# A change to a kernel

A Trainium2 kernel in raw Bass. Each change is traced through the code before it is run; then its result is given, and at the end why.

## The inputs

From the reference program:

~~~python
D_MODEL = 1024
BATCH = 1
SEQ = 1024
DEPTH = 2
GRID_W = 64
CTX_LEN = 256
F32 = jnp.float32
ALPHA = (2.0 * DEPTH) ** 0.25
BETA = (8.0 * DEPTH) ** -0.25
LN_EPS = 1e-5
NORM_EPS = 1e-6
NEG = -1e30
GLA_HEADS = 4
GLA_DK = 64
GLA_DV = 128
GLA_RANK = 16
GLA_TAU = 16.0
GLA_CHUNK = 64
NA_HEADS = 8
NA_DH = 64
NA_KH = 8
NA_KW = 16
ML_HEADS = 4
ML_DQK = 64
ML_DV = 128
ML_CHUNK = 64
SW_HEADS = 8
SW_KV_HEADS = 2
SW_DH = 64
SW_WINDOW = 128
SW_BLOCK = 128
ROPE_BASE = 10000.0
GLA_W = GLA_HEADS * GLA_DV
NA_W = NA_HEADS * NA_DH
ML_W = ML_HEADS * ML_DV
SW_W = SW_HEADS * SW_DH
EVEN_SPLITS = (GLA_HEADS * GLA_DK, GLA_HEADS * GLA_DK, GLA_W, GLA_W, 2 * GLA_RANK, NA_W, NA_W, NA_W, NA_W)
ODD_SPLITS = (ML_HEADS * ML_DQK, ML_HEADS * ML_DQK, ML_W, ML_W, 4 * ML_HEADS, SW_W, SW_KV_HEADS * SW_DH, SW_KV_HEADS * SW_DH, SW_W)
EVEN_IN = sum(EVEN_SPLITS)
ODD_IN = sum(ODD_SPLITS)
EVEN_OUT = GLA_W + NA_W
ODD_OUT = ML_W + SW_W
N_EVEN = (DEPTH + 1) // 2
N_ODD = DEPTH // 2
def setup_inputs(seed: int = 0) -> dict:
    key = jax.random.key(seed)
    ks = jax.random.split(key, 20)
    def nrm(k, shape, scale):
        return jax.random.normal(k, shape, F32) * scale
    ml_base = jnp.stack([jnp.full((ML_HEADS,), -1.0, F32), jnp.linspace(3.0, 6.0, ML_HEADS, dtype=F32)])
    return {
        'x': nrm(ks[0], (BATCH, SEQ, D_MODEL), 1.0),
        'c': nrm(ks[1], (BATCH, D_MODEL), 1.0),
        'ctx': nrm(ks[2], (BATCH, CTX_LEN, D_MODEL), 1.0),
        'c_ctx': nrm(ks[3], (D_MODEL,), 1.0),
        'w_ada': nrm(ks[4], (DEPTH, D_MODEL, 3 * D_MODEL), 0.5 * D_MODEL ** -0.5),
        'b_ada': nrm(ks[5], (DEPTH, 3 * D_MODEL), 0.02),
        'ln_g': 1.0 + nrm(ks[6], (DEPTH, D_MODEL), 0.02),
        'ln_b': nrm(ks[7], (DEPTH, D_MODEL), 0.02),
        'w_in_even': nrm(ks[8], (N_EVEN, D_MODEL, EVEN_IN), D_MODEL ** -0.5),
        'w_out_even': nrm(ks[9], (N_EVEN, EVEN_OUT, D_MODEL), BETA * EVEN_OUT ** -0.5),
        'gla_gate_w': nrm(ks[10], (N_EVEN, 2, GLA_RANK, GLA_HEADS * GLA_DK), GLA_RANK ** -0.5),
        'gla_gate_b': 2.0 + nrm(ks[11], (N_EVEN, 2, GLA_HEADS * GLA_DK), 0.1),
        'gla_norm_g': 1.0 + nrm(ks[12], (N_EVEN, GLA_W), 0.02),
        'na_rpb': nrm(ks[13], (N_EVEN, NA_HEADS, 2 * NA_KH - 1, 2 * NA_KW - 1), 0.1),
        'w_in_odd': nrm(ks[14], (N_ODD, D_MODEL, ODD_IN), D_MODEL ** -0.5),
        'w_out_odd': nrm(ks[15], (N_ODD, ODD_OUT, D_MODEL), BETA * ODD_OUT ** -0.5),
        'ml_gate_b': ml_base[None, None] + nrm(ks[16], (N_ODD, 2, 2, ML_HEADS), 0.1),
        'ml_norm_g': 1.0 + nrm(ks[17], (N_ODD, ML_W), 0.02),
        'sw_sink': nrm(ks[18], (N_ODD, SW_HEADS), 0.5),
    }
def setup_inputs(seed=0):
    import zlib
    import numpy as np
    out = dict(_drawn_inputs(seed))
    spreads = {}
    factors = {'ctx': 3.936,
     'c_ctx': 3.433,
     'b_ada': 6.716,
     'gla_gate_w': 4.282,
     'gla_gate_b': 8.0,
     'gla_norm_g': 38.57,
     'na_rpb': 64.0,
     'ml_norm_g': 60.042,
     'sw_sink': 64.0}
    for name, (base, spread) in spreads.items():
        noise = np.random.default_rng([zlib.crc32(name.encode()), seed]).standard_normal(out[name].shape)
        drawn = base * np.exp(spread * noise) if base else spread * noise
        out[name] = jnp.asarray(drawn.astype(out[name].dtype))
    for name, factor in factors.items():
        out[name] = (out[name] * factor).astype(out[name].dtype)
    return out
~~~

## The kernel

This version passes the check below. Parts that the changes do not touch are left out, as marked.

~~~python
from collections import namedtuple
from contextlib import ExitStack
import numpy as np
import concourse.bass as bass
from concourse import mybir
ALU = mybir.AluOpType
ACT = mybir.ActivationFunctionType
AX_X = mybir.AxisListType.X
F32 = mybir.dt.float32
P = 128
D = 1024
KT = D // P
LAT = 1024
CTX = 256
T = CTX + LAT
NT = T // P
CT = CTX // P
# ... lines 18 to 25 left out
DH = 64
QSCALE = DH ** -0.5
# ... lines 28 to 44 left out
VG = 8 * 3 + CT
GATE_ROWS = 64
WBUFS = 5
CHUNKS_ALL = [(0, CTX), (CTX, 512), (CTX + 512, 512)]
CHUNKS_LAT = CHUNKS_ALL[1:]
LAST = CTX + 768
TAIL_ACT = 5
FAST = (((0, 256), (512, 256)), ((CTX, 192), (CTX + 384, 192)))
NORMS = ([(0, 512), (512, 512), (LAST, 256)], [(0, 0), (CTX, 384), (CTX + 384, 384), (LAST, 256)])
# ... lines 54 to 56 left out
                  ("reset", 512), ("mask", 3 * CHUNK)):
    CONST[_name] = (_off, _w)
    _off += _w
# ... lines 60 to 66 stand in the diff
GATES_AT = 2 * LAT
GATES_SUM_AT = GATES_AT + 32 * KT
TABLES_W = GATES_SUM_AT + P
# ... lines 70 to 103 left out
N_UNITS = (len(units_even(0)), len(units_odd(0)))
def early_gate(l, f):
    return l == 1 and f >= 4
# ... lines 107 to 111 left out
def scan_order(d):
    if d == 0:
        return list(range(NT))
# ... lines 115 to 121 stand in the diff
    slots, passed = (sum(s[0] == "gap" for s in main) if marked else len(main)), 0
    units, ropes = [], []
    for s in filler:
        if s[0] in BEHIND:
            ropes.append(s)
# ... lines 127 to 138 left out
    for s in main:
# ... lines 140 to 150 left out
        while done < passed * len(units) // slots:
            out += units[done]
            done += 1
            other = other if under_way() else 0
# ... lines 155 to 192 left out
def paced(l, ci, head, centre, square, scale, following=0.8):
# ... lines 194 to 200 left out
    for t0, n in chunks:
        bank, stage = Slot(), Slot()
        out += [("mm", kind, dest, t0, n, bank, stage, part) for part in range(4)]
        if dest in ("rq", "kk") and t0 >= CTX:
# ... lines 205 to 207 left out
    items = [(h, o, w) for h in range(2) for o, w, _ in unit.chunks] + [None]
# ... lines 209 to 211 left out
def attention(l, fills, others):
    units = [(j, i) for j in range(4) for i in range(N_UNITS[l])]
    steps, n, per = [], len(units), N_UNITS[l]
    def named(x):
        j, i = units[x]
        return ("att", l, j, i), unit_of(("att", l, j, i))
    for x in range(-2, n + 1):
        step = []
        turns = [("ptrans", *named(x), g) for g in range(len(turn_groups(named(x)[1])))] if 0 <= x < n else []
        if 0 <= x < n:
            step.append(("recip", *named(x)))
        new = named(x + 2) if x + 2 < n else None
        if new:
            step += [("scores", *new), ("top", *new, 0)]
        step += turns[:2]
        if new:
            step += [("top", *new, 1), ("exp", *new)]
        step += [("gap",)] + turns[2:] + [("gap",)]
        if 0 <= x - 1 < n:
            step.append(("pv", *named(x - 1)))
        steps.append(step)
    out, at = [], 0
    for j in range(4):
        last = j == 3
        to = len(steps) if last else (j + 1) * per - l
        weave = interleave if l else alternate
        out += weave([s for step in steps[at:to] for s in step], fills[j])
        at = to
        if not last:
            to = (j + 1) * per + 3
            out += weave([s for step in steps[at:to] for s in step], others[j])
            at = to
    return [("one_bank", l, True)] + out + [("one_bank", l, False)]
def scans(l, fills):
    steps = [dict(l=l, p=p, i=i, t=(scan_order(0)[i], scan_order(1)[i]), wanted=(l == 0 or i >= CT))
             for p in range(2) for i in range(NT)]
    for q in steps:
        q["second"] = q["t"][0] in scan_order(1)[:q["i"]]
        assert q["second"] == (q["t"][1] in scan_order(0)[:q["i"]])
        q["d"] = (0, 1) if q["t"][0] < q["t"][1] else (1, 0)
        q["t"] = tuple(sorted(q["t"]))
    out, main = [], []
    for x in range(2 * NT + 3):
        if x in (NT, NT + 3):
            out += interleave(main, fills[x > NT])
            main = []
        now, one, two, three = (steps[x - y] if 0 <= x - y < 2 * NT else None for y in range(4))
        turned = three and three["second"] and three["wanted"]
        if l:
            main += [("rows_store",), ("ml_load", now)] if x == 0 else []
            main += [("lin_norm", three)] * bool(turned) + ([("ml_update", two), ("ml_past", two)] if two else [])
            main += [("ml_load", steps[x + 1])] if x + 1 < 2 * NT else []
            main += [("ml_attend", one)] * bool(one) + ([("ml_keys", now), ("ml_mask", now)] if now else [])
            main += [("ml_inside", two)] * bool(two) + [("lin_turn", three, Slot())] * bool(turned)
            main += [("lin_out", two)] * bool(two) + [("lin_square", two)] * bool(two and two["second"] and two["wanted"])
            main += [("lin_mul", now)] * bool(now) + [("gap",)]
            continue
        main += [("lin_square", three)] * bool(turned) + ([("lin_chunk", two, 0), ("lin_inside", two)] if two else [])
        main += [("lin_attend", one)] * bool(one) + [("lin_scale", now)] * bool(now) + [("lin_chunk", two, 1)] * bool(two)
        main += [("lin_keys", one)] * bool(one) + [("lin_out", two)] * bool(two) + [("gap",)]
        main += [("lin_norm", three), ("lin_turn", three, Slot())] if turned else []
        main += [("lin_mul", now)] * bool(now) + [("gap",)]
    return out + interleave(main, fills[2])
# ... lines 275 to 287 left out
def fast_projection(l, ps):
    out = []
    for g in range(KT // 2):
        first, middle, second, third = (Slot() for _ in range(4))
# ... lines 292 to 305 left out
def norm(l, ci):
    out = []
    for f in range(KT):
        out.append(("centre", l, ci, f))
    out += [("square_sum", l, ci), ("rstd", l, ci)]
    out += [("scale", l, ci, f) for f in range(KT)]
    return out if l else out + [("next", ci, f) for f in range(KT)]
# ... lines 313 to 334 stand in the diff
        out += project((group, j, w), w, chunks_q if w == "q" else CHUNKS_ALL)
    return out if group == "na" else out + values(group, j)
def between(products, extra):
    ends = [i + 1 for i, s in enumerate(products)
            if s[0] != "mm" and (i + 1 == len(products) or products[i + 1][0] == "mm")
            or s[0] == "mm" and s[7] == 3 and (i + 1 == len(products) or products[i + 1][0] == "mm")]
    out, at, used = [], 0, 0
    for n, e in enumerate(ends):
        out += products[at:e]
        at = e
# ... lines 345 to 351 left out
def cut_after(steps, n):
    at = [i for i, x in enumerate(steps) if x[0] == "pair"][n]
    return steps[:at], steps[at:]
ROW_PARTS = ((0, CTX + 512), (CTX + 512, T))
def make_schedule():
# ... lines 357 to 385 left out
    s += q[:4] + sum(([turn, x] for turn, x in zip(turns, q[4:])), []) + turns[4:]
    s += [("banks", 2)]
    k, v = project(("ml", 1, "k"), "k", CHUNKS_ALL), values("ml", 1)
    vv, kk = project(("sw", 0, "v"), "vv", CHUNKS_ALL), project(("sw", 0, "k"), "kk", CHUNKS_ALL)
    first = k[:4] + v[:8] + k[4:8] + vv[:4] + k[8:] + v[8:] + vv[4:]
# ... lines 391 to 401 stand in the diff
        at = last.index(("top", ("att", 1, j, i), unit_of(("att", 1, j, i)), 1)) + 1
        last[at:at] = x
    s += last + [("banks", 6)]
# ... lines 405 to 411 left out
    for n, st in enumerate(s):
        if st[0] == "pair":
            last_use[st[4]] = n
    for n, st in enumerate(s):
        st = list(st)
# ... lines 417 to 430 left out
        at = {"mm": 5, "ada": 3, "ada_turn": 3, "lin_turn": 2, "rows_turn": 2, "gate0": 2, "gate_sums": 2, "gates": 3, "gates_sum": 3, "fast": 5, "pair": 4}.get(st[0])
        if at is not None and st[at] is not None:
            fresh, slot = st[at] not in banks, st[at]
# ... lines 434 to 444 left out
        if st[0] in ("mm", "rope"):
            staged = st[2] == "gate" or (st[2] in ("rq", "kk") and st[3] >= CTX)
            st[6] = stages.setdefault(st[6], len(stages)) if staged else None
        if st[0] in ("gates", "gates_sum"):
# ... lines 449 to 455 stand in the diff
BANK_OF, FORMER, BANK_TURN, BEFORE_ATT = {}, {}, {0: -1, 1: -2}, {}
SCHEDULE = make_schedule()
LAST_PRODUCT = {s[1]: s for s in SCHEDULE if s[0] == "mm" and s[2] != "lr"}
FIRST = [("ada", 0, _f) for _s in SCHEDULE if _s[0] == "ada" and _s[3] is None for _f in _s[2]]
# ... lines 460 to 462 left out
               list(TILE_PAIRS[_s[1]]) if _s[0] == "tile_sum" and _s[2] == 0 else
# ... lines 464 to 466 left out
WEIGHT_AT = {k: n for n, k in enumerate(PLAN)}
# ... lines 468 to 485 left out
def readers(pair):
    if pair[0] in ("gla", "ml"):
        return [("lin_pe", pair[0] == "ml", pair[1]), ("lin_dve", pair[0] == "ml", pair[1])]
    return [("att_pe", int(pair[0] == "sw"), pair[1])]
def before(uid, n=1):
    _, l, j, i = uid
# ... lines 492 to 514 left out
    def at(self, key):
        name, value = self.known[key] if self.known is not None else ("vector_done", 1)
        return self.sems[name], value
# ... lines 518 to 524 left out
def build(nc, a, known):
    with ExitStack() as stack:
# ... lines 527 to 532 left out
        at, up = c.at, c.up
        hT = sb("hT", [P, KT, T])
        yT = sb("yT", [P, KT, T])
        weights = sb("weights", [P, WBUFS, KT, P])
        pair = sb("pair", [P, 2, 2 * T + VG * P])
        kvT = sb("kvT", [P, T])
        kvV = sb("kvV", [P, NT, P])
# ... lines 540 to 543 left out
        vstage = sb("vstage", [P, 2, 512])
# ... lines 545 to 555 left out
        turned = bank("turned", 2)
# ... lines 557 to 560 left out
        PJ = [bank("proj0"), mixed[:, 1024:1536], SC[:, 0:512], SC[:, 512:1024], MI, OV]
# ... lines 562 to 629 left out
        def lin(at, n=2):
# ... lines 631 to 699 left out
        def token_part(m, k):
            if m == 5:
                return yT[:, 2 * k:2 * k + 2, 0:HALF // 2]
            ap = tables[:, 2 * LAT + (0 if m == 6 else 4) * HALF:]
            if m == 4 and k == 2:
                ap, k = pair[:, 1, 2 * T + VG * P - HALF:], 0
            elif m == 4 and k == 3:
                ap, k = gate_w, 0
            return ap[:, k * HALF:(k + 1) * HALF].rearrange("p (h n) -> p h n", h=2)
        def halves(ap):
            return ap.rearrange("p (h n) -> p h n", h=2)
        def half_at(x):
            return slice(CTX + x * HALF, CTX + (x + 1) * HALF)
# ... lines 713 to 764 left out
        def step_before(q, first=0, by=1):
# ... lines 766 to 925 left out
        def _(pe):
# ... lines 927 to 973 left out
            def s_fast(l, ps, g, m, u):
# ... lines 975 to 978 left out
                if m == 1:
                    pe.wait_ge(*at(("tsum", l, ps)))
                    pe.wait_ge(*at(("weight", one)))
# ... lines 982 to 985 left out
                elif m == 4:
                    pe.wait_ge(*at(("weight", two)))
# ... lines 988 to 1006 left out
            def s_mm(kind, dest, t0, n, u, stage, part):
                w = WEIGHT_AT.get(kind)
                src = yT if dest == "out" else hT
                if part == 0:
                    pe.wait_ge(*at(("lr_loaded",) if dest == "lr" else ("weight", w)))
# ... lines 1012 to 1014 left out
                    if kind[:2] == ("ml", 0):
                        for ci in norms_of(t0, n):
                            pe.wait_ge(*at(("h1", ci)))
                    if dest == "out" and kind[2] == 0:
                        for f in range(KT):
                            early = early_gate(kind[1], f)
                            pe.wait_ge(*at(("y_turned", kind[1], f) if early else ("gated", kind[1], f, CHUNKS_ALL[chunk_of(t0)][0])))
# ... lines 1022 to 1036 left out
                for k in range(2 * part, 2 * part + 2):
                    if dest == "lr":
                        pe.wait_ge(*at(("modulated", k)))
                        rows = slice(32 * (k % 3), 32 * (k % 3 + 1))
# ... lines 1041 to 1062 left out
            def s_pair(g, m, part, u, stage):
                one, two = tile_of(g, 0), tile_of(g, 1)
                left = {1: one[:, 0:4], 6: sum_two, 2: one[:, 4:8], 7: two[:, 0:4], 5: sum_one, 4: two[:, 4:8], 3: one[:, 4:8]}[m]
                if part == 0:
                    if m in (1, 6, 5) or m == 7 or (m == 4 and not kept_apart(g)):
                        wait_bank(pe, u)
                    if m == 1:
                        for kind in TILE_PAIRS[g]:
                            pe.wait_ge(*at(("weight", WEIGHT_AT[kind])))
                    if m == 6:
                        pe.wait_ge(*at(("token_parts", 1, 3)))
# ... lines 1074 to 1081 stand in the diff
                    if m == 3:
                        pe.wait_ge(*at(("quarter", g, 5)))
                        pe.wait_ge(*at(("tile_sum", g, 3)))
                to = halves(PJ[BANK_OF[u]][:, 0:HALF])
# ... lines 1086 to 1095 left out
            def s_gates(t0, n, u, stage):
                pe.wait_ge(*at(("tables",)))
                for ci in norms_of(t0, n):
                    pe.wait_ge(*at(("h1", ci)))
                wait_bank(pe, u)
                for k in range(KT):
                    rows = slice(32 * (k % 4), 32 * (k % 4) + 32)
# ... lines 1103 to 1105 left out
            def s_gates_sum(t0, n, u, stage):
                pe.wait_ge(*at(("staged", stage)))
# ... lines 1108 to 1110 left out
            def s_scores(uid, unit):
                _, l, j, i = uid
                if i == 0:
                    for w in (("rq",) if l else ("q", "k")):
                        pe.wait_ge(*at(("filled", "sw" if l else "na", j, w)))
                    if l:
                        pe.wait_ge(*at(("filled", "sw", 0, "kk")))
                        pe.wait_ge(*at(("filled", "sw", 0, "vv")))
                    if j == 0:
                        pe.wait_ge(*at(("lin_dve", l, 1)))
                        pe.wait_ge(*at(("lin_act", l, 1)))
                        pe.wait_ge(*at(("proj_free", BEFORE_ATT[l])))
# ... lines 1123 to 1127 left out
                for part in ("ctx", "lat") if unit.ctx_first else ("lat", "ctx"):
                    if part == "lat" and not unit.nk:
                        continue
                    for hh in range(2):
                        rows = slice(hh * DH, (hh + 1) * DH)
# ... lines 1133 to 1142 left out
            def s_ptrans(uid, unit, g):
# ... lines 1144 to 1159 left out
            def s_pv(uid, unit):
                _, l, j, i = uid
                vals = kvV[:, :, :] if l else pg(att_slot(l, j))
                if l == 0 and i == 0:
                    pe.wait_ge(*at(("filled", "na", j, "v")))
# ... lines 1165 to 1254 left out
                        last = nc.tensor.matmul(out_of(1, h, x), buf(q, "at")[:, o:o + P], pv(lin_slot(1, p))[:, t, h, 0:VW],
                                                start=False, stop=True, skip_group_check=True)
# ... lines 1257 to 1291 left out
                            last = nc.tensor.matmul(out_of(l, h, x)[r, :], buf(q, "at")[r, o:o + CHUNK],
                                                    pv(lin_slot(l, p))[r, t, h, 0:P], start=False,
                                                    stop=False, skip_group_check=True)
                done(last, ("inside", l, p, i))
            def s_lin_chunk(q, n):
# ... lines 1297 to 1300 left out
                if n == 0 and i == 0:
                    pe.wait_ge(*at(("filled", "gla", p, "v0")))
# ... lines 1303 to 1360 left out
        def _(dve):
            V = nc.vector
            def link(ins, *keys):
                ins.then_inc(*up("vector_done", *keys))
                dve.wait_ge(*c.last("vector_done"))
            def s_setup():
# ... lines 1367 to 1373 left out
                pairs = [x.rearrange("p (k n) -> p k n", n=2) for x in (cond, rstat[:, :])]
# ... lines 1375 to 1382 left out
            def s_ada_turn(l, fs, u):
                dve.wait_ge(*at(("ada_turn", l, fs[0])))
                turned = ada_turn_bank(fs, u).rearrange("p (f n) -> p f n", n=32)[:, :, 0:2]
# ... lines 1386 to 1394 left out
            def s_modulate(k):
                dve.wait_ge(*at(("x", k)))
                for w, (t0, n) in ((1, (0, CTX)), (0, (CTX, LAT))):
                    link(V.tensor_scalar(hT[:, k, t0:t0 + n], hT[:, k, t0:t0 + n], mods[:, 0, 8 + k, w:w + 1],
                                         mods[:, 0, k, w:w + 1], ALU.mult, ALU.add),
                         *([] if w else [("modulated", k)]))
            def s_mm(kind, dest, t0, n, u, stage, part):
# ... lines 1402 to 1413 stand in the diff
                        dve.wait_ge(*at(r))
                    link(V.tensor_copy(value_tiles(kind, t0), two_tiles(u)), ("proj_free", u),
                         *([("filled", *kind)] if t0 + n == T else []))
                elif dest == "gate":
                    l, f = kind[1], kind[2]
                    e, y = vstage[:, stage % 2, 0:n], yT[:, f, t0:t0 + n]
                    if early_gate(l, f):
                        dve.wait_ge(*at(("gate_read", stage)))
                        link(V.tensor_copy(y, ps), ("proj_free", u))
                        dve.wait_ge(*at(("staged", stage)))
                        link(V.tensor_tensor(y, y, e, ALU.mult), ("gate_early", f, t0), ("stage_used", stage))
                        return
                    dve.wait_ge(*at(("y_turned", l, f)))
                    dve.wait_ge(*at(("gate_read", stage)))
                    link(V.tensor_tensor(y, y, ps, ALU.mult), ("proj_free", u))
                    dve.wait_ge(*at(("staged", stage)))
                    link(V.tensor_tensor(y, y, e, ALU.mult), ("gated", l, f, t0), ("stage_used", stage))
                elif dest == "out":
                    l, f = kind[1], kind[2]
                    i = RESID_AT[(l, f, t0)]
                    dve.wait_ge(*at(("proj", u)))
# ... lines 1435 to 1453 left out
            def s_tsum(l, ps, x):
                t0, n = FAST[l][ps]
                b11, b12, b21, b22 = (yT[:, k:k + 4, t:t + n] for k in (0, 4) for t in (t0, t0 + n))
                t1, t2, t4 = (token_sum(l, ps, m) for m in (5, 6, 4))
                if x == 0:
                    if l == 0:
                        dve.wait_ge(*at(("att_pe", 0, 3)))
# ... lines 1461 to 1467 left out
            def s_fast(l, ps, g, m, u):
# ... lines 1469 to 1472 left out
                first, second = (x_stage[r1 % 4][:, x:x + n] for x in (0, n)), (x_stage[r2 % 4][:, x:x + n] for x in (0, n))
                (res11, res12), (res21, res22) = first, second
                kept, fifth, u2, u3 = (partial(x, n) for x in range(4))
                def gate(f, half):
# ... lines 1477 to 1489 left out
                    link(V.tensor_tensor(u2, ps_, kept, ALU.add), ("proj_free", u), ("first_used", l, ps, g))
# ... lines 1491 to 1509 left out
            def s_rope(kind, dest, t0, n, u, stage):
                dve.wait_ge(*at(("staged", stage)))
# ... lines 1512 to 1516 left out
                else:
                    slot, prev = pair_slot(kind)
                    for r in readers(prev) if t0 == CTX else []:
                        dve.wait_ge(*at(r))
                    dst, key = pq(slot)[:, t0:t0 + n], ("filled", "sw", kind[1], "rq")
                lo = t0 - CTX
                link(V.stream_shuffle(dst, st, [(r + 16) % 32 for r in range(32)]))
# ... lines 1524 to 1544 stand in the diff
                link(V.scalar_tensor_tensor(out=dst, in0=dst, scalar=scale, in1=tables[:, LAT + lo:LAT + lo + n],
                                            op0=ALU.mult, op1=ALU.mult))
                link(V.scalar_tensor_tensor(out=st, in0=st, scalar=scale, in1=tables[:, lo:lo + n],
                                            op0=ALU.mult, op1=ALU.mult))
                link(V.tensor_tensor(dst, dst, st, ALU.add), ("stage_used", stage), ("rotated", *kind, t0),
                     *([("filled", "sw", kind[1], "rq")] if (t0 + n == T) != bool(kind[1] % 2) else []))
            def s_pair(g, m, part, u, stage):
# ... lines 1552 to 1556 left out
                dve.wait_ge(*at(("pair", g, m)))
                if m == 6:
                    dve.wait_ge(*at(("first_copied", g)))
                    link(V.tensor_tensor(upper, ps, upper, ALU.add), ("proj_free", u))
                    return
                if m == 7:
                    link(V.tensor_tensor(lower, ps, upper, ALU.add), *([("third_made", g)] if kept_apart(g) else [("proj_free", u)]))
                    return
                tile, half = QUARTER_OF[m]
                kind, t0 = TILE_PAIRS[g][tile], CTX + half * HALF
# ... lines 1567 to 1585 stand in the diff
                        link(V.tensor_copy(y, ps), *free)
                    else:
                        link(V.tensor_tensor(y, ps, other, ALU.add), *free)
# ... lines 1589 to 1609 stand in the diff
                dve.wait_ge(*at(("scores", uid)))
                lo, n = unit_cols(unit)
                if before(uid, 3):
                    dve.wait_ge(*at(("turned", before(uid, 3), turned_by(before(uid, 3), hh))))
# ... lines 1614 to 1621 left out
            def s_recip(uid, unit):
# ... lines 1623 to 1627 left out
            def s_ptrans(uid, unit, g):
                _, l, j, i = uid
                if g % 2:
                    dve.wait_ge(*at(("turned", uid, g)))
# ... lines 1632 to 1635 left out
            def s_pv(uid, unit):
                _, l, j, i = uid
# ... lines 1638 to 1673 left out
                    link(V.tensor_tensor(two(weigh(q)), two(weigh(q)), by_heads(q, "add"), ALU.add), ("masked", q["p"], q["i"]))
# ... lines 1675 to 1682 left out
                link(V.tensor_tensor(two(buf(q, "at")), attended(), two(weigh(q)), ALU.mult), ("attend_done", 1, p, i))
# ... lines 1684 to 1695 left out
            def s_lin_mul(q):
                l, p, i = q["l"], q["p"], q["i"]
                slot = lin_slot(l, p)
                dve.wait_ge(*at(("scale" if l else "scale_act", l, p, i)))
                if l:
                    dve.wait_ge(*at(("decays", p, i)))
                    if (p, i) == (0, 0):
                        dve.wait_ge(*at(("rows_turned", NT - 2)))
# ... lines 1704 to 1735 left out
                link(V.tensor_tensor(two(buf(q, "at")), of_two(2), by_heads(q, "mask"), ALU.mult), ("attend_done", l, p, i))
# ... lines 1737 to 1797 left out
            def s_rows(part):
                lo, hi = ROW_PARTS[part]
                dve.wait_ge(*at(("gates_filled", hi)))
                for ci in norms_of(lo, hi - lo):
                    dve.wait_ge(*at(("spill", ci)))
                if part == 0:
                    dve.wait_ge(*at(("att_pe", 0, 3)))
# ... lines 1805 to 1822 left out
                first, then = slice(CTX - 1, None, -1), slice(T - 1, CTX - 1, -1)
# ... lines 1824 to 1842 left out
            def s_centre(l, ci, f):
                t0, n = NORMS[l][ci]
                if f == 0:
                    dve.wait_ge(*at(("sum", l, t0)))
# ... lines 1847 to 1884 left out
            def s_blend():
                scale, shift = mods[:, 1, 8:16, :], mods[:, 1, 0:8, :]
# ... lines 1887 to 1890 left out
            def s_next(ci, f):
                t0, n = NORMS[0][ci]
                dve.wait_ge(*at(("h1_made", ci, f)))
                y = yT[:, f, t0:t0 + n]
# ... lines 1895 to 1902 stand in the diff
                    "lin_attend": s_lin_attend, "lin_keys": s_lin_keys, "lin_chunk": s_lin_chunk, "lin_out": s_lin_out, "lin_norm": s_lin_norm, "rows": s_rows,
                    "centre": s_centre, "square_sum": s_square_sum, "scale": s_scale, "blend": s_blend, "next": s_next}
            for s in SCHEDULE:
# ... lines 1906 to 1908 left out
        def _(act):
            def link(ins, *keys):
                ins.then_inc(*up("scalar_done", *keys))
                act.wait_ge(*c.last("scalar_done"))
            def run(out, in_, func, keys=(), **kw):
                link(nc.scalar.activation(out, in_, func, **kw), *keys)
# ... lines 1915 to 1918 left out
            def s_gates(t0, n, u, stage):
                act.wait_ge(*at(("proj", u)))
                act.wait_ge(*at(("stage_used", stage - 2)))
                run(vstage[:, stage % 2, 0:n], PJ[BANK_OF[u]][:, 0:n], ACT.Copy, [("staged", stage), ("proj_free", u)])
            def s_gates_sum(t0, n, u, stage):
                act.wait_ge(*at(("proj", u)))
# ... lines 1925 to 1931 left out
            def s_early_copy():
                def copy(w, t0, n, keys=()):
                    run((pq if w == "q" else pk)(0)[:, t0:t0 + n], early_bank(w, t0), ACT.Copy, keys,
                        scale=QSCALE if w == "q" else 1.0)
                act.wait_ge(*at(("early", "q")))
                for t0, n in CHUNKS_LAT:
                    copy("q", t0, n)
                act.wait_ge(*at(("early", "k")))
                copy("q", 0, CTX, [("filled", "gla", 0, "q")])
                for t0, n in CHUNKS_ALL:
                    copy("k", t0, n, [("filled", "gla", 0, "k")] if t0 + n == T else [])
            def s_mm(kind, dest, t0, n, u, stage, part):
                if part != 3:
                    return
# ... lines 1946 to 1952 stand in the diff
                    if stage >= 2:
                        act.wait_ge(*at(("stage_used", stage - 2)))
                    else:
# ... lines 1956 to 1961 left out
                    else:
                        run(st, ps, ACT.Copy, [("staged", stage), ("proj_free", u)],
                            scale=QSCALE if dest == "rq" else 1.0)
# ... lines 1965 to 1968 left out
                elif dest == "v":
                    ci = chunk_no(t0)
                    if kind[1]:
                        act.wait_ge(*at(("v_stored", kind[1] - 1, t0)))
                    tiles_of = kvV[:, t0 // P:(t0 + n) // P, :]
# ... lines 1974 to 1979 stand in the diff
                else:
                    slot, prev = pair_slot(kind)
                    for r in readers(prev) if prev and t0 in (0, CTX) else []:
# ... lines 1983 to 1987 left out
                    run(dst, ps, ACT.Copy, [("proj_free", u)] + ([("filled", *kind)] if t0 + n == T else []),
                        scale=QSCALE if scaled else 1.0)
            def s_pair(g, m, part, u, stage):
# ... lines 1991 to 1993 left out
                if m == 1:
                    act.wait_ge(*at(("pair", g, 1)))
                    if g:
                        act.wait_ge(*at(("gated_quarter" if kept_apart(g - 1) else "quarter", g - 1, 3)))
# ... lines 1998 to 2002 left out
                act.wait_ge(*at(("stage_used", stage - 2)))
                e = vstage[:, stage % 2, 0:HALF]
                if kind[0] == "sw":
                    act.wait_ge(*at(("pair", g, 2)))
                    run(e, ps, ACT.Copy, [("staged", stage), ("proj_free", u)])
                    return
                if not kept_apart(g):
                    act.wait_ge(*at(("quarter", g, m)))
                    src = yT[:, kind[2], half_at(QUARTER_OF[m][1])]
                elif m == 2:
                    act.wait_ge(*at(("pair", g, 2)))
                    src = ps
# ... lines 2015 to 2021 stand in the diff
                if m not in (1, 5):
                    return
                n = FAST[l][ps][1]
                act.wait_ge(*at(("fast", l, ps, g, m)))
                if (ps, g, m) == (0, 0, 1):
                    for stage in LAST_STAGES[l]:
                        act.wait_ge(*at(("stage_used", stage)))
# ... lines 2029 to 2033 left out
            def s_exp(uid, unit):
                _, l, j, i = uid
# ... lines 2036 to 2043 left out
            def s_ptrans(uid, unit, g):
                if g % 2:
                    return
                act.wait_ge(*at(("turned", uid, g)))
# ... lines 2048 to 2051 left out
            def s_gate0(x, u):
                act.wait_ge(*at(("gate", x)))
# ... lines 2054 to 2096 left out
            def s_lin_turn(q, u):
                l, p, i = q["l"], q["p"], q["i"]
                act.wait_ge(*at(("proj", u)))
# ... lines 2100 to 2119 left out
            def s_rows_turn(t, u):
                act.wait_ge(*at(("proj", u)))
                src = PJ[BANK_OF[u]][:, 0:6 * GATE_ROWS].rearrange("p (i g r) -> p i g r", i=6, g=2)[:, :, :, 0:4]
# ... lines 2123 to 2140 left out
            def s_scale(l, ci, f):
                t0, n = NORMS[l][ci]
                act.wait_ge(*at(("scaled", l, ci, f)))
                if l == 0:
                    parts = [(1, 0, CTX), (0, CTX, n)] if t0 == 0 else [(0, t0, t0 + n)]
                    for w, lo, hi in parts:
                        run(hT[:, f, lo:hi], yT[:, f, lo:hi], ACT.Identity,
                            ([("h1_made", ci, f)] + ([("h1", ci)] if f == KT - 1 else [])) if w == 0 else [],
                            scale=blend[:, 0, f, w:w + 1], bias=blend[:, 1, f, w:w + 1])
# ... lines 2150 to 2152 left out
                scale = {"scale": col("ln_g", l * 8 + f)} if tail(l, ci) else {}
# ... lines 2154 to 2163 left out
        def _(pool):
            def s_ptrans(uid, unit, g):
                if uid[1] and g == len(turn_groups(unit)) - 1:
                    _, l, j, i = uid
                    t0 = max(x[0] for x in CHUNKS_LAT if x[0] <= unit.t * P)
                    pool.wait_ge(*at(("pt", uid, g)))
                    pool.wait_ge(*at(("gate_early", 4 + j, t0)))
                    at_col = 2 * len(unit.chunks) * P
                    sums = prob_t[i % 2][:, at_col:at_col + P]
                    pool.tensor_tensor(sums, sums, unit_tokens(yT[:, 4 + j, :], unit), ALU.mult).then_inc(
                        *up("pool_done", ("sums_gated", uid)))
            def s_recip(uid, unit):
                pool.wait_ge(*at(("recip", uid)))
                if before(uid, 2):
                    two_back = before(uid, 2)
                    pool.wait_ge(*at(("turned", two_back, len(turn_groups(unit_of(two_back))) - 1)))
                sums = stat[:, number(uid) % 4, 6:8].unsqueeze(2).broadcast_to([P, 2, DH])
                pool.tensor_copy(sums_wide[uid[3] % 2].rearrange("p (h n) -> p h n", h=2), sums).then_inc(
                    *up("pool_done", ("sums_wide", uid)))
# ... lines 2183 to 2188 stand in the diff
                if x == 0:
                    pool.wait_ge(*at(("weight", WEIGHT_AT[TILE_PAIRS[g][1]])))
                    if g:
                        pool.wait_ge(*at(("pair", g - 1, 5)))
                    else:
                        pool.wait_ge(*at(("rows_stored",)))
                    linked(pool.tensor_tensor(sum_one, a21, a22, ALU.add), ("tile_sum", g, 0))
                elif x == 1:
                    pool.wait_ge(*at(("weight", WEIGHT_AT[TILE_PAIRS[g][0]])))
                    linked(pool.tensor_tensor(a21, a11, a21, ALU.subtract), ("tile_sum", g, 1))
                elif x == 2:
                    if g:
                        pool.wait_ge(*at(("pair", g - 1, 6)))
                    linked(pool.tensor_tensor(sum_two, sum_one, a11, ALU.subtract), ("tile_sum", g, 2))
# ... lines 2203 to 2209 stand in the diff
    return c.new
def constants():
    i = np.arange(P)
# ... lines 2213 to 2242 left out
def weight_tiles(w):
# ... lines 2244 to 2251 left out
    def columns(kind):
# ... lines 2253 to 2257 left out
        if k in ("gla", "ml"):
            src, p = (we if k == "gla" else wod), kind[1]
# ... lines 2260 to 2321 left out
def declare(nc, arrays):
    a = {n: nc.dram_tensor(f"in_{n}", v.shape, F32, kind="ExternalInput").ap() for n, v in arrays.items()}
    a["x1T"] = nc.dram_tensor("x1T", (KT, P, T), F32, kind="Internal").ap()
    a["values"] = nc.dram_tensor("values", (4, T, P), F32, kind="Internal").ap()
    a["rows"] = nc.dram_tensor("rows", (GATE_ROWS, 2, T), F32, kind="Internal").ap()
# ... lines 2327 to 2333 left out
    for _ in range(2):
# ... lines 2335 to 2339 left out
~~~

## The check

Each version is built for the chip and then run in the instruction-level simulator with its race detector on. The run must end, and the outputs must be finite and agree with the reference within bounds. A version can fail by a data race, a semaphore race, a deadlock, NaN or inf, wrong values, a read of memory that it has not written, or a refusal by the build. The simulator fills memory that was never written with NaN and refuses most reads of bytes that still belong to an earlier tile.

## Change 1, to the kernel above

~~~diff
--- before.py
+++ after.py
@@ -60,7 +60,7 @@
 CONST_W = _off
 HALF = LAT // 2
 SPARE_W = 2 * HALF
-TILE_PAIRS = ((("gate", 1, 4), ("gate", 1, 5)), (("gate", 1, 6), ("gate", 1, 7)), (("sw", 0, "q"), ("sw", 1, "q")),
+TILE_PAIRS = ((("gate", 1, 4), ("gate", 1, 5)), (("sw", 0, "q"), ("sw", 1, "q")), (("gate", 1, 6), ("gate", 1, 7)),
               (("gate", 1, 0), ("gate", 1, 1)), (("sw", 2, "q"), ("sw", 3, "q")), (("gate", 1, 2), ("gate", 1, 3)))
 PRODUCTS = (1, 6, 2, 7, 5, 4, 3)
 QUARTER_OF = {2: (0, 0), 5: (1, 1), 4: (1, 0), 3: (0, 1)}
@@ -115,7 +115,7 @@
     return list(range(CT - 1, -1, -1)) + list(range(NT - 1, CT - 1, -1))
 class Slot:
     pass
-BEHIND = ("rope", "vgather", "gate_sums", "token_parts", "token_last", "tile_sum", "quarter_gated")
+BEHIND = ("rope", "vgather", "gate_sums", "token_parts", "token_last", "tile_sum", "quarter_gated", "quarter_turned")
 def interleave(main, filler):
     out, done, other = [], 0, 0
     marked = any(s[0] == "gap" for s in main)
@@ -313,22 +313,26 @@
 def kept_apart(g):
     kind = TILE_PAIRS[g][0]
     return kind[0] == "gate" and not early_gate(*kind[1:])
-def pair_products(g, following=None):
-    x1, x2, y1, y2, y3 = (Slot() for _ in range(5))
-    slot = {1: x1, 2: x1, 6: y1, 7: y2, 5: x2, 4: y2 if kept_apart(g) else y3, 3: x2}
-    stage = {m: Slot() for m in QUARTER_OF}
-    gate = TILE_PAIRS[g][0][0] == "gate"
-    out = []
-    for m in PRODUCTS:
-        steps = [("pair", g, m, part, slot[m], stage.get(m)) for part in range(2)]
-        late = {7: 2, 4: 5, 3: 4}.get(m)
-        gated = [("quarter_gated", g, late, stage[late])] if late and gate else []
-        out += steps[:1] + gated + steps[1:]
-        if m == 7:
-            out.append(("tile_sum", g, 3))
-        if following is not None and m in (5, 4):
-            out += [("tile_sum", following, x) for x in ((0, 1) if m == 5 else (2,))]
-    return out + ([("quarter_gated", g, 3, stage[3])] if gate else [])
+def pair_products(gs, following=None):
+    out, behind = [], []
+    for n, g in enumerate(gs):
+        x1, x2, y1, y2, y3 = (Slot() for _ in range(5))
+        slot = {1: x1, 2: x1, 6: y1, 7: y2, 5: x2, 4: y2 if kept_apart(g) else y3, 3: x2}
+        stage = {m: Slot() for m in QUARTER_OF}
+        rows = [[("pair", g, m, part, slot[m], stage.get(m))] for m in PRODUCTS for part in range(2)]
+        rows[0] += behind
+        name = "quarter_gated" if TILE_PAIRS[g][0][0] == "gate" else "quarter_turned"
+        places = {2: 7, 5: 10, 4: 13} if name == "quarter_gated" else {2: 6, 5: 10, 4: 12}
+        for m, at in places.items():
+            rows[at].append((name, g, m, stage[m]))
+        behind = [(name, g, 3, stage[3])]
+        rows[6].append(("tile_sum", g, 3))
+        after = gs[n + 1] if n + 1 < len(gs) else following
+        if after is not None:
+            for x in range(3):
+                rows[10 + x].append(("tile_sum", after, x))
+        out.append(rows)
+    return [sum(rows, []) for rows in out], behind
 def qkv(group, j, chunks_q=CHUNKS_ALL):
     out = []
     for w in ("q", "v", "k") if group == "na" else ("q", "k"):
@@ -391,11 +395,17 @@
     for x in range(4):
         first.insert(12 + 8 * x, ("token_parts", 1, x))
     second = kk + [("tile_sum", 0, x) for x in range(3)]
-    pairs = [pair_products(g, g + 1 if g + 1 < len(TILE_PAIRS) else None) for g in range(len(TILE_PAIRS))]
-    s += scans(1, [first, second[:-3], second[-3:] + [("token_last", 1)] + pairs[0] + pairs[1] + pairs[2]])
-    (one, two), (three, four) = cut_after(pairs[3], 11), cut_after(pairs[5], 3)
+    early, behind = pair_products((0, 1, 2), 3)
+    third = second[-3:] + sum(early, [])
+    at = third.index(next(x for x in third if x[0] == "pair" and x[2] == 6))
+    third[at:at] = [("token_last", 1, k) for k in range(4)]
+    s += scans(1, [first, second[:-3], third])
+    pairs, end = pair_products((3, 4, 5))
+    pairs[0][1:1] = behind
+    pairs[2] += end
+    (one, two), (three, four) = cut_after(pairs[0], 11), cut_after(pairs[2], 3)
     four, five = cut_after(four, 7)
-    last = attention(1, [one, pairs[4], four, []], [two, three, five])
+    last = attention(1, [one, pairs[1], four, []], [two, three, five])
     singles = weight_sums(1, 0) + weight_sums(1, 1) + weight_sums(1, 2)
     places = [((2, i), singles[i:i + 1]) for i in range(8)] + [((3, i), singles[8 + i:9 + i]) for i in range(4)]
     for (j, i), x in places + [((3, 6), token_sums(1, 0)[:2]), ((3, 7), token_sums(1, 0)[2:])]:
@@ -449,7 +459,7 @@
             st[4] = stages.setdefault(st[4], len(stages))
         if st[0] == "pair" and st[5] is not None:
             st[5] = stages.setdefault(st[5], len(stages))
-        if st[0] == "quarter_gated":
+        if st[0] in ("quarter_gated", "quarter_turned"):
             st[3] = stages[st[3]]
         out.append(tuple(st))
     return out
@@ -1074,8 +1084,10 @@
                         pe.wait_ge(*at(("tile_sum", g, 2)))
                     if m == 2:
                         pe.wait_ge(*at(("first_copied", g)))
+                    if m == 5 and kept_apart(g):
+                        pe.wait_ge(*at(("exp_read", g, 2)))
                     if m == 7:
-                        pe.wait_ge(*at(("token_last", 1)))
+                        pe.wait_ge(*at(("token_last", 1, 3)))
                         pe.wait_ge(*at(("tile_sum", g, 1)))
                     if m == 4 and kept_apart(g):
                         pe.wait_ge(*at(("third_made", g)))
@@ -1402,12 +1414,7 @@
                 if part != 3:
                     return
                 ps = PJ[BANK_OF[u]][:, 0:n]
-                if dest == "vv":
-                    dve.wait_ge(*at(("proj", u)))
-                    dve.wait_ge(*at(("sum", 0, LAST)))
-                    link(V.tensor_copy(kvV[:, t0 // P:(t0 + n) // P, :], ps.rearrange("p (t n) -> p t n", n=P)),
-                         ("proj_free", u), *([("filled", "sw", 0, "vv")] if t0 + n == T else []))
-                elif dest == "vt":
+                if dest == "vt":
                     dve.wait_ge(*at(("proj", u)))
                     prev = pair_slot(kind)[1]
                     for r in readers(prev) if prev and t0 == 0 else []:
@@ -1524,21 +1531,6 @@
                 link(V.tensor_tensor(dst, dst, tables[:, LAT + lo:LAT + lo + n], ALU.mult))
                 link(V.tensor_tensor(st, st, tables[:, lo:lo + n], ALU.mult))
                 link(V.tensor_tensor(dst, dst, st, ALU.add), ("stage_used", stage), *([key] if t0 + n == T else []))
-            def s_token_parts(l, k):
-                if k == 0:
-                    dve.wait_ge(*at(("rows_turned", NT - 2)))
-                    dve.wait_ge(*at(("gates_filled", T)))
-                    for ci in range(len(NORMS[0])):
-                        dve.wait_ge(*at(("h1", ci)))
-                b11, b12, b21, b22 = (halves(hT[:, f, half_at(x)]) for f in (k, k + 4) for x in range(2))
-                link(V.tensor_tensor(token_part(5, k), b12, b11, ALU.subtract))
-                link(V.tensor_tensor(token_part(6, k), b22, token_part(5, k), ALU.subtract))
-                link(V.tensor_tensor(token_part(4, k), b21, token_part(6, k), ALU.subtract), ("token_parts", l, k))
-            def s_token_last(l):
-                for kind in (("ml", 1, "q"), ("ml", 1, "k"), ("sw", 0, "kk"), ("ml", 1, "v0"), ("sw", 0, "vv")):
-                    dve.wait_ge(*at(("filled", *kind)))
-                b12, b22 = (hT[:, f:f + 4, half_at(1)] for f in (0, 4))
-                link(V.tensor_tensor(b12, b22, b12, ALU.subtract), ("token_last", l))
             def rotate(kind, t0, n, st, stage, scale):
                 dst, lo = rotated_queries(kind[1])[:, t0:t0 + n], t0 - CTX
                 link(V.stream_shuffle(dst, st, [(r + 16) % 32 for r in range(32)]))
@@ -1567,19 +1559,9 @@
                 other = upper if m == 3 or (m == 4 and kept_apart(g)) else lower
                 free = [("quarter", g, m)] + ([("proj_free", u)] if m != 5 else [])
                 if kind[0] == "sw":
-                    if kind[1] < 2:
-                        for r in readers(("ml", 0)):
-                            dve.wait_ge(*at(r))
-                    else:
-                        dve.wait_ge(*at(("att_pe", 1, 0)))
-                        for r in readers(("ml", 1)):
-                            dve.wait_ge(*at(r))
-                    st = vstage[:, stage % 2, 0:HALF]
-                    if m == 2:
-                        dve.wait_ge(*at(("staged", stage)))
-                    else:
-                        link(V.tensor_tensor(st, ps, other, ALU.add), *free)
-                    rotate(kind, t0, HALF, st, stage, QSCALE)
+                    if m != 2:
+                        dve.wait_ge(*at(("stage_used", stage - 2)))
+                        link(V.tensor_tensor(vstage[:, stage % 2, 0:HALF], ps, other, ALU.add), *free)
                 elif not kept_apart(g):
                     y = yT[:, kind[2], half_at(half)]
                     if m == 2:
@@ -1589,21 +1571,35 @@
                 elif m == 2:
                     y = yT[:, kind[2], half_at(half)]
                     dve.wait_ge(*at(("y_turned", kind[1], kind[2])))
-                    dve.wait_ge(*at(("gate_read", stage)))
+                    dve.wait_ge(*at(("exp_read", g, 2)))
                     link(V.tensor_tensor(y, y, ps, ALU.mult), *free)
                 else:
                     link(V.tensor_tensor(upper if m == 3 else lower, ps, other, ALU.add), *free)
+            def s_quarter_turned(g, m, stage):
+                tile, half = QUARTER_OF[m]
+                kind = TILE_PAIRS[g][tile]
+                if kind[1] < 2:
+                    for r in readers(("ml", 0)):
+                        dve.wait_ge(*at(r))
+                else:
+                    dve.wait_ge(*at(("att_pe", 1, 0)))
+                    for r in readers(("ml", 1)):
+                        dve.wait_ge(*at(r))
+                if m == 2:
+                    dve.wait_ge(*at(("staged", stage)))
+                rotate(kind, CTX + half * HALF, HALF, vstage[:, stage % 2, 0:HALF], stage, QSCALE)
             def s_quarter_gated(g, m, stage):
                 tile, half = QUARTER_OF[m]
                 _, l, f = TILE_PAIRS[g][tile]
+                if not kept_apart(g):
+                    return
                 t0 = CTX + half * HALF
                 e, y = vstage[:, stage % 2, 0:HALF], yT[:, f, half_at(half)]
                 dve.wait_ge(*at(("staged", stage)))
-                if kept_apart(g) and m != 2:
+                if m != 2:
                     dve.wait_ge(*at(("y_turned", l, f)))
                     link(V.tensor_tensor(y, y, upper if m == 3 else lower, ALU.mult))
-                link(V.tensor_tensor(y, y, e, ALU.mult), ("gate_early", f, t0) if early_gate(l, f) else ("gated", l, f, t0),
-                     ("stage_used", stage), ("gated_quarter", g, m))
+                link(V.tensor_tensor(y, y, e, ALU.mult), ("gated", l, f, t0), ("stage_used", stage), ("gated_quarter", g, m))
             def s_top(uid, unit, hh):
                 _, l, j, i = uid
                 st = stat[:, number(uid) % 4, :]
@@ -1895,8 +1891,7 @@
                 link(V.tensor_scalar(y, y, col("ln_g", f), col("ln_b", f), ALU.mult, ALU.add), ("x_after", 0, ci, f))
             part = {"setup": s_setup, "ada": s_ada, "ada_turn": s_ada_turn,
                     "modulate": s_modulate, "mm": s_mm, "fast": s_fast, "wsum": s_wsum, "tsum": s_tsum,
-                    "token_parts": s_token_parts, "token_last": s_token_last, "pair": s_pair,
-                    "quarter_gated": s_quarter_gated,
+                    "pair": s_pair, "quarter_gated": s_quarter_gated, "quarter_turned": s_quarter_turned,
                     "rope": s_rope, "top": s_top, "recip": s_recip, "ptrans": s_ptrans, "pv": s_pv,
                     "gate_sums": s_gate_sums, "lin_scale": s_lin_scale, "lin_mul": s_lin_mul, "ml_keys": s_ml_keys,
                     "ml_mask": s_ml_mask, "ml_attend": s_ml_attend, "ml_update": s_ml_update,
@@ -1946,7 +1941,7 @@
                 ps = PJ[BANK_OF[u]][:, 0:n]
                 if dest == "out":
                     return
-                if dest in ("vv", "vt"):
+                if dest == "vt":
                     return
                 act.wait_ge(*at(("proj", u)))
                 if stage is not None:
@@ -1974,6 +1969,10 @@
                     run(tiles_of, ps.rearrange("p (t n) -> p t n", n=P), ACT.Copy, [("proj_free", u)])
                     nc.scalar.dma_start(a["values"][kind[1], t0:t0 + n, :].rearrange("(t p) n -> p t n", p=P), tiles_of).then_inc(
                         *up(f"values_stored{ci}", ("v_stored", kind[1], t0), by=16))
+                elif dest == "vv":
+                    act.wait_ge(*at(("sum", 0, LAST)))
+                    run(kvV[:, t0 // P:(t0 + n) // P, :], ps.rearrange("p (t n) -> p t n", n=P), ACT.Copy,
+                        [("proj_free", u)] + ([("filled", "sw", 0, "vv")] if t0 + n == T else []))
                 elif dest == "kk":
                     act.wait_ge(*at(("lin_pe", False, 1)))
                     run(kvT[:, t0:t0 + n], ps, ACT.Copy, [("proj_free", u)])
@@ -2015,7 +2014,7 @@
                 else:
                     act.wait_ge(*at(("quarter", g, m)))
                     src = upper if m == 3 else lower
-                run(e, src, ACT.Exp, [("gate_read", stage)], scale=-1.0)
+                run(e, src, ACT.Exp, [("exp_read", g, m)], scale=-1.0)
                 run(e, e, ACT.Ln, bias=col("one", 0))
                 run(e, e, ACT.Exp, [("staged", stage)], scale=-1.0)
             def s_fast(l, ps, g, m, u):
@@ -2183,6 +2182,21 @@
             def linked(ins, *keys):
                 ins.then_inc(*up("pool_done", *keys))
                 pool.wait_ge(*c.last("pool_done"))
+            def s_token_parts(l, k):
+                if k == 0:
+                    pool.wait_ge(*at(("rows_turned", NT - 2)))
+                    pool.wait_ge(*at(("gates_filled", T)))
+                    for ci in range(len(NORMS[0])):
+                        pool.wait_ge(*at(("h1", ci)))
+                b11, b12, b21, b22 = (halves(hT[:, f, half_at(x)]) for f in (k, k + 4) for x in range(2))
+                linked(pool.tensor_tensor(token_part(5, k), b12, b11, ALU.subtract))
+                linked(pool.tensor_tensor(token_part(6, k), b22, token_part(5, k), ALU.subtract))
+                linked(pool.tensor_tensor(token_part(4, k), b21, token_part(6, k), ALU.subtract), ("token_parts", l, k))
+            def s_token_last(l, k):
+                for kind in (("ml", 1, "q"), ("ml", 1, "k"), ("sw", 0, "kk"), ("ml", 1, "v0"), ("sw", 0, "vv")):
+                    pool.wait_ge(*at(("filled", *kind)))
+                b12, b22 = (hT[:, f, half_at(1)] for f in (k, k + 4))
+                linked(pool.tensor_tensor(b12, b22, b12, ALU.subtract), ("token_last", l, k))
             def s_tile_sum(g, x):
                 one, two = tile_of(g, 0), tile_of(g, 1)
                 a11, a12, a21, a22 = one[:, 0:4], one[:, 4:8], two[:, 0:4], two[:, 4:8]
@@ -2203,7 +2217,16 @@
                 else:
                     pool.wait_ge(*at(("pair", g, 2)))
                     linked(pool.tensor_tensor(a12, a12, sum_two, ALU.subtract), ("tile_sum", g, 3))
-            part = {"ptrans": s_ptrans, "recip": s_recip, "tile_sum": s_tile_sum}
+            def s_quarter_gated(g, m, stage):
+                tile, half = QUARTER_OF[m]
+                f = TILE_PAIRS[g][tile][2]
+                if kept_apart(g):
+                    return
+                e, y = vstage[:, stage % 2, 0:HALF], yT[:, f, half_at(half)]
+                pool.wait_ge(*at(("staged", stage)))
+                linked(pool.tensor_tensor(y, y, e, ALU.mult), ("gate_early", f, CTX + half * HALF), ("stage_used", stage))
+            part = {"ptrans": s_ptrans, "recip": s_recip, "tile_sum": s_tile_sum, "token_parts": s_token_parts,
+                    "token_last": s_token_last, "quarter_gated": s_quarter_gated}
             for s in SCHEDULE:
                 if s[0] in part:
                     part[s[0]](*s[1:])
~~~

### Trace

1. Hunks in order.
 - `TILE_PAIRS`: pair 1 becomes (sw 0, sw 1), pair 2 becomes (gate 6, gate 7).
 - `BEHIND` gains `quarter_turned`.
 - `pair_products` takes several groups. It places gating and turning steps by row, and hands group g's m=3 step to the next group's row 0.
 - `make_schedule`: `token_last` is split in four, groups 0-2 go in the scans, groups 3-5 in attention; stage numbering covers the new step.
 - PE: a wait on `exp_read` for m=5, and `token_last` gets a chunk index.
 - DVE loses the `vv` copy, `token_parts` and `token_last`. The sw rotation leaves `s_pair` for `s_quarter_turned`. Non-kept gating leaves.
 - ACT gains the `vv` copy, and `gate_read` becomes `exp_read` in `s_pair`.
 - Pool gains `token_parts`, `token_last` and early `quarter_gated`.

2. Operands of the moved Pool work. `yT`, `hT`, `tables`, `pair` and `gate_w` are sliced by `token_part` and `half_at`, `vstage` by `stage % 2` and `0:HALF`. The printed allocations of `hT`, `yT`, `pair` and `vstage` are `sb`, and none of the moved operands is a PSUM bank. GpSimd has no PSUM port but needs none. Shapes: `halves` gives [P,2,256], and `token_part(5,k)` is `yT[:, 2k:2k+2, 0:256]`, the same shape. Legal.

3. Does Pool `token_parts` overwrite context columns of `yT` while the layer-0 spill still reads them? Its waits name `rows_turned`, `gates_filled` and `h1`, not `spill`. DVE `s_rows` does wait for ("spill", ci) for its part, and the last row turn (NT-2 = 8, tokens 1024 on) should consume rows of part 1. The PE turn lines are left out, but the chain DVE rows, PE turn, ACT `rows_turned`, Pool is the evident one.

4. `token_last` on Pool rewrites `hT[:, k, half_at(1)]`. It waits for five `filled` keys, among them ("sw", 0, "vv"), which ACT now signals at t0+n == T. PE product 7 waits for ("token_last", 1, 3), the last of four linked instructions. The four steps stand before pair m=6, hence before `tile_sum` (0, 3). The names agree.

5. `vv` on ACT: `act.wait_ge(*at(("proj", u)))` precedes the branch, then ("sum", 0, LAST), then a copy out of PSUM into fp32 `kvV`, with `proj_free`. The `vt` early return no longer catches it. Every chunk is linked, so `filled` covers all three.

6. Stages. Products with a stage come in order 2, 5, 4, 3, so numbers s, s+1, s+2, s+3. Rows: m=1 in 0,1; 6 in 2,3; 2 in 4,5; 7 in 6,7; 5 in 8,9; 4 in 10,11; 3 in 12,13. For sw, m=4 on DVE (row 11) waits for `stage_used` of m=2, turned after row 6. m=3 (row 13) waits for m=5's, turned after row 10. The next group's m=5 (row 9) waits for m=3's, turned in its row 0. No circle inside this sequence as written.

7. Kept-apart groups: m=5 leaves its quarter in `lower`, and m=4 overwrites `lower` at row 11. Its gating after row 10 waits for `staged`, so ACT has read `lower`, and the DVE multiply precedes the overwrite. `upper` from m=3 is read by ("quarter_gated", g, 3), for group 3 in the next row 0, for group 5 at the end of `pairs[2]`. ACT's next m=1 waits for ("gated_quarter", g-1, 3). Closed.

8. Early gates on Pool: ACT reads y, signals `staged`, and Pool multiplies and signals `gate_early`. Group 2's last one (f=6) is put after pair (3, 1, 0), in attention's first fill, long before head pair 2 needs it. Fine.

9. The same postponement for sw groups: who needs the m=3 rotation, and when? QUARTER_OF[3] = (0, 1), so for group 4 it is kind ("sw", 2, "q"), half 1, t0+n == T. `rotate` signals ("filled", "sw", 2, "rq") when `(t0 + n == T) != bool(kind[1] % 2)`: for kind 2 exactly at this quarter. Before the change the rotation ran inside `s_pair` (4, 3), all within fills[1]. Now ("quarter_turned", 4, 3) stands after pair (5, 1, 0), which `cut_after(pairs[2], 3)` puts in `three`, that is others[1].

10. Where does attention consume it? Steps run x = -2.., so step index k carries `scores` of unit k. For j=1, fills[1] covers steps up to index 2·per-2, since `to = (j+1)*per - l` with l=1. others[1] is woven into steps 2·per-1 to 2·per+2. Unit 2·per is (j=2, i=0), so its `scores` and both `top` steps lie in the second of these four steps.

11. The weave by hand. Each step has two gaps, so slots = 8. `three` holds three pair parts: (5,1,0), (5,1,1), (5,6,0), units 3 if each part is one unit. `while done < passed * len(units) // slots`: passed=1 gives 0, passed=2 gives 0, passed=3 gives 9//8 = 1. The third gap is the first gap of step 2·per. That step's order is recip, scores, top 0, turns, top 1, exp, then the gap. So pair (5,1,0), and the turning step listed behind it, come after `scores` and `top` of (j=2, i=0).

12. Could the left-out rope lines of `interleave` lift the step earlier? They are not shown. The set is named BEHIND and its members follow their producers in the filler; the printed floor formula emits nothing from the units before the third gap. Lifting it ahead would need a rule the printed lines do not suggest.

13. Consequence. PE `s_scores` at i == 0 does `pe.wait_ge(*at(("filled", "sw" if l else "na", j, w)))` with j=2, w="rq". The count belongs to `vector_done`, incremented by the last instruction of `s_quarter_turned(4, 3)`. DVE runs the schedule in order and reaches `s_top` of that unit first: `dve.wait_ge(*at(("scores", uid)))`. PE waits for the rotation, while DVE waits for the scores and holds the rotation behind them. Neither moves, and the later waits on ACT and Pool pile up behind.

14. The other sw group: group 1's m=3 turns after pair (2,1,0), inside the scans, before any attention scores. Kinds 1 and 3 signal at m=4, row 12 of their own group. Only kind 2 is hit.

15. Weighing: Pool's new writes appear ordered by transitive waits, and stages and buffers close. The circle of steps 9-13 does not depend on timing, only on schedule order; its one soft spot is the unseen rope placement. The forecast is a hang at the first scores of head pair 2 in layer 1.

Verdict before the run: it deadlocks (chance of passing: 14 in 100).

### Result

The version deadlocked.

~~~text
DeadlockException: Deadlock detected!
simulate(): machine quiescent with 5 timeline(s) still parked — deadlock:
  Core 0: PE waits for DVE, DVE waits for PE.
  Core 0: PE is stuck at I-7449 (EventSemaphore, just before kernel.py:1149): vector_done (Sem111) is 1207 and must be >= 1222. DVE I-17114 (ISA, kernel.py:1615) would add 1, but comes 2 instructions after I-12377, where DVE is stuck; 304 more instructions would add to it.
  Core 0: DVE is stuck at I-12377 (EventSemaphore, just before kernel.py:1615): tensor_done (Sem110) is 764 and must be >= 765. PE I-7454 (Matmult, kernel.py:1152) would add 1, but comes 5 instructions after I-7449, where PE is stuck; 172 more instructions would add to it.
  Core 0: SP is stuck at I-677 (DMACopy, kernel.py:813): tensor_done (Sem110) is 764 and must be >= 780. PE I-7454 (Matmult, kernel.py:1152) would add 1, but comes 5 instructions after I-7449, where PE is stuck; 172 more instructions would add to it.
  Core 0: ACT is stuck at I-15957 (EventSemaphore, just before kernel.py:1909): tensor_done (Sem110) is 764 and must be >= 766. PE I-7454 (Matmult, kernel.py:1152) would add 1, but comes 5 instructions after I-7449, where PE is stuck; 172 more instructions would add to it.
  Core 0: PL is stuck at I-16878 (EventSemaphore, just before kernel.py:2172): scalar_done (Sem112) is 930 and must be >= 936. ACT I-15958 (Activation, kernel.py:1909) would add 1, but comes 1 instruction after I-15957, where ACT is stuck; 175 more instructions would add to it.
~~~

## Trying a fix

Steps 9 to 13 found it. PE I-7449, in `s_scores`, needs `vector_done` 1222 against 1207; DVE I-12377, before line 1615, needs PE's `tensor_done` 765 against 764. A repair must put ("quarter_turned", 4, 3) back at the end of `pairs[1]`, keeping the other hand-overs.

~~~diff
--- before.py
+++ after.py
@@ -403,4 +403,5 @@
     pairs, end = pair_products((3, 4, 5))
     pairs[0][1:1] = behind
+    pairs[1].append(pairs[2].pop(1))
     pairs[2] += end
     (one, two), (three, four) = cut_after(pairs[0], 11), cut_after(pairs[2], 3)
~~~

`pairs[2][1]` is the handed-over turning step, so it now ends `fills[1]`, ahead of the first scores of head pair 2. Its stage, numbered at the pair step, and its order behind pair (4, 3) stay. `cut_after` counts only pair steps, so its cuts stay. The circle should open. Remaining risks are the unseen placing of trailing steps in `interleave` and a race in the work moved to Pool that the deadlock hid. Chance of passing: 71 in 100.

The patched version passed the check.

The run confirms that with ("quarter_turned", 4, 3) at the end of `pairs[1]` the circle is gone, and that the moved Pool work, unchanged, passes; the patched version was not run on a chip. The patch cures the fault and keeps the rest of the change. It gives up only the postponing of this one rotation past pair (5, 1, 0). The left-out placing of trailing steps in `interleave` did not undo it. The "must" above was too strict: any place after pair (4, 3) that DVE reaches before its first `s_top` of head pair 2 opens this circle.

## Why change 1 failed

The rule, from the code and the message: a queue stopped at a wait cannot reach a later instruction that the other queue needs. Before the change `rotate` ran inside DVE's `s_pair` (4, 3), at the last pair step of `fills[1]`, so in DVE's order the signal preceded the wait for the first scores of head pair 2. By the Trainium skill's PSUM page the VectorE queue is strict FIFO and TensorE starts its matmuls in program order, so a chip should hang too (inferred, not run).

The trace in hindsight. The forecast was right. Steps 9 to 13 decided it, step 11 most: 9//8 = 1 at the third gap, recounted and correct. Step 14 also holds: group 1's postponed turn falls in the scans, and kinds 1 and 3 signal at m=4. Steps 11 and 12 rested on left-out `interleave` lines ("units 3 if each part is one unit", the rope placement); the deadlock shows that nothing lifted the rotation ahead. Step 3 rested on left-out turning lines and a chain called evident. The moved Pool work, the ACT `vv` copy and the stage order of steps 2 to 8 also stand in the patched version, so the simulator accepts them; that settles nothing about a chip.

To carry over. When a change postpones a step into the next group's list, find the list in which it lands, run the interleaving by hand, and check that its own engine still reaches it before that engine's first wait for a result that can come only after the postponed step.
